# A change to a kernel

A Trainium2 kernel in raw Bass. Each change is traced through the code before it is run; then its result is given, and at the end why.

## The inputs

From the reference program:

~~~python
D_MODEL = 1024
BATCH = 1
SEQ = 512
DEPTH = 1
DEC_BATCH = 8
DEC_SEQ = 1
PAST_LEN = 4096
PAGE_SIZE = 128
N_META = 16
RWKV_WIDTH = D_MODEL // 2
RWKV_HEAD_DIM = 64
RWKV_HEADS = RWKV_WIDTH // RWKV_HEAD_DIM
DECAY_LORA = 64
AAA_LORA = 64
GATE_LORA = 128
SHIFT_WIDTH = 3 * RWKV_WIDTH + DECAY_LORA + AAA_LORA + GATE_LORA
LNX_EPS = 64e-5
RET_WIDTH = D_MODEL // 2
RET_HEADS = 4
RET_KEY_DIM = RET_WIDTH // RET_HEADS
RET_VAL_DIM = RET_WIDTH // RET_HEADS
RET_CHUNK = 128
ROPE_BASE = 10000.0
IN_WIDTH = SHIFT_WIDTH + 4 * RET_WIDTH + 2 * D_MODEL
N_GROUPS = 4
EXPERTS_PER_GROUP = 4
N_EXPERTS = N_GROUPS * EXPERTS_PER_GROUP
TOP_K = 2
EXPERT_FF = 256
RMS_EPS = 1e-6
kernel_name = "rwkv7_retention_hier_moe_step"
F32 = jnp.float32
_drawn_inputs = setup_inputs
def setup_inputs(seed: int = 0) -> dict:
    key = jax.random.key(seed)
    ks = jax.random.split(key, 40)
    n = lambda i, shape, s: jax.random.normal(ks[i], shape, F32) * s
    L = DEPTH
    return {
        'x_prompt': n(0, (BATCH, SEQ, D_MODEL), 1.0),
        'x_sample': n(1, (DEC_BATCH, DEC_SEQ, D_MODEL), 1.0),
        'state_wkv': n(2, (L, DEC_BATCH, RWKV_HEADS, RWKV_HEAD_DIM, RWKV_HEAD_DIM), 1.0),
        'state_shift': n(3, (L, DEC_BATCH, SHIFT_WIDTH), 1.0),
        'state_ret': n(4, (L, DEC_BATCH, RET_HEADS, RET_KEY_DIM, RET_VAL_DIM), 0.5),
        'meta_tokens': n(5, (N_META, D_MODEL), 1.0),
        'norm1_g': 1.0 + n(6, (L, D_MODEL), 0.05),
        'w_in': n(7, (L, D_MODEL, IN_WIDTH), D_MODEL ** -0.5),
        'shift_mu': jax.random.uniform(ks[8], (L, SHIFT_WIDTH), F32),
        'decay_w0': jax.random.uniform(ks[9], (L, RWKV_WIDTH), F32, -6.0, 1.0),
        'decay_up': n(10, (L, DECAY_LORA, RWKV_WIDTH), 0.1),
        'aaa_a0': n(11, (L, RWKV_WIDTH), 0.1),
        'aaa_up': n(12, (L, AAA_LORA, RWKV_WIDTH), 0.5 * AAA_LORA ** -0.5),
        'gate_up': n(13, (L, GATE_LORA, RWKV_WIDTH), GATE_LORA ** -0.5),
        'k_k': 0.85 + n(14, (L, RWKV_WIDTH), 0.05),
        'k_a': 1.0 + n(15, (L, RWKV_WIDTH), 0.05),
        'r_k': n(16, (L, RWKV_HEADS, RWKV_HEAD_DIM), 0.1),
        'lnx_w': 1.0 + n(17, (L, RWKV_WIDTH), 0.05),
        'lnx_b': n(18, (L, RWKV_WIDTH), 0.01),
        'w_branch_a': n(19, (L, RWKV_WIDTH, D_MODEL), RWKV_WIDTH ** -0.5),
        'w_branch_b': n(20, (L, RET_WIDTH, D_MODEL), RET_WIDTH ** -0.5),
        'w_out': n(21, (L, D_MODEL, D_MODEL), D_MODEL ** -0.5),
        'norm2_g': 1.0 + n(22, (L, D_MODEL), 0.05),
        'router_group_w': n(23, (L, D_MODEL, N_GROUPS), D_MODEL ** -0.5),
        'router_group_b': n(24, (L, N_GROUPS), 0.01),
        'router_expert_w': n(25, (L, D_MODEL, N_EXPERTS), D_MODEL ** -0.5),
        'router_expert_b': n(26, (L, N_EXPERTS), 0.01),
        'expert_w_gate': n(27, (L, N_EXPERTS, D_MODEL, EXPERT_FF), D_MODEL ** -0.5),
        'expert_w_up': n(28, (L, N_EXPERTS, D_MODEL, EXPERT_FF), D_MODEL ** -0.5),
        'expert_w_down': n(29, (L, N_EXPERTS, EXPERT_FF, D_MODEL), EXPERT_FF ** -0.5),
        'final_norm_g': 1.0 + n(30, (D_MODEL,), 0.05),
    }
def setup_inputs(seed=0):
    import zlib
    import numpy as np
    out = dict(_drawn_inputs(seed))
    spreads = {}
    factors = {'lnx_b': 5.41, 'router_group_b': 7.312, 'router_expert_b': 8.0}
    for name, (base, spread) in spreads.items():
        noise = np.random.default_rng([zlib.crc32(name.encode()), seed]).standard_normal(out[name].shape)
        drawn = base * np.exp(spread * noise) if base else spread * noise
        out[name] = jnp.asarray(drawn.astype(out[name].dtype))
    for name, factor in factors.items():
        out[name] = (out[name] * factor).astype(out[name].dtype)
    return out
~~~

## The kernel

This version passes the check below. Parts that the changes do not touch are left out, as marked.

~~~python
import math
from contextlib import ExitStack
import numpy as np
import concourse.bass as bass
from concourse import mybir
F32 = mybir.dt.float32
I32 = mybir.dt.int32
BF16 = mybir.dt.bfloat16
ALU = mybir.AluOpType
ACT = mybir.ActivationFunctionType
AX = mybir.AxisListType
P = 128
D = 1024
KD = D // P
META, SEQ, NB = 16, 512, 8
TP = META + SEQ
T = TP + NB
HT = T // 2
PAST = 4096
NP = 4
# ... lines 21 to 27 stand in the diff
NE, NG, EPG, FF = 16, 4, 4, 256
SLOTS = P
TT = (T + P - 1) // P
LASTT = T - (TT - 1) * P
# ... lines 32 to 35 left out
UNUSED = 4096
# ... lines 37 to 45 left out
for _name, _w in [("norm1_g", KD), ("mu", SHIFT_TILES), ("w0", NP), ("a0", NP), ("kk", NP), ("ka", NP),
                  ("rk", NP), ("lnw", NP), ("lnb", NP), ("norm2_g", KD)]:
    VEC[_name] = _n
    _n += _w
# ... lines 50 to 57 stand in the diff
    CON[_name] = (_n, _w)
    _n += _w
NCON = _n
NKEEP = CON["perm"][0]
NFIRST = CON["ones"][0] + P
def constants():
    t = np.zeros((P, NCON), np.float32)
    def put(name, a):
        o, w = CON[name]
        a = np.asarray(a, np.float32).reshape(a.shape[0], -1)
        t[:a.shape[0], o:o + w] = a
    p = np.arange(P)
    put("ident", np.eye(P))
    put("bones", (p[:, None] // 64 == p[None] // 64))
    put("ones", np.ones((P, P)))
    perm = np.zeros((P, P))
# ... lines 74 to 76 left out
    put("perm", perm)
    put("tri", p[:, None] < p[None])
    pos = np.concatenate([np.arange(TP), np.full(NB, PAST)]).astype(np.float32)
    inv = np.float32(10000.0) ** (-np.arange(64, dtype=np.float32) / np.float32(64))
    ang = (pos[None] * inv[p // 2][:, None]).astype(np.float32)
    put("cos", np.cos(ang))
    put("sin", np.sin(ang))
    lg = np.log(1.0 - 2.0 ** (-5.0 - np.arange(RH)))
    diff = np.arange(TP)[None] - p[:, None]
    put("dec", np.stack([np.where(diff >= 0, np.exp(np.maximum(diff, 0) * g), 0) for g in lg], 1))
    tok = np.arange(TT)[None, :] * P + p[:, None]
    put("dend", np.stack([np.where(tok < TP, np.exp(np.maximum(TP - 1 - tok, 0) * g), 0) for g in lg], 2))
    put("reset", np.broadcast_to(np.arange(TP) % C != 0, (P, TP)))
# ... lines 90 to 97 stand in the diff
    put("smask", (p[:, None] - META == np.arange(NB)[None]))
    put("tie", np.broadcast_to((np.arange(4)[None] < np.arange(4)[:, None]).reshape(-1), (P, 16)))
    put("valid", tok < T)
    put("slot", np.broadcast_to(np.arange(SLOTS), (P, SLOTS)))
    put("more", np.broadcast_to(np.arange(1, ROUNDS) * CAP, (P, ROUNDS - 1)))
    put("split", np.tile(np.stack(np.broadcast_arrays(p[:, None], np.arange(TT)[None] - UNUSED // P), 2), (1, 2, 1)))
    put("code", np.broadcast_to([CAP * place_of(e) for e in range(NE)], (P, NE)))
    put("edge", np.broadcast_to(np.arange(NPASS + 1) * P, (P, NPASS + 1)))
# ... lines 106 to 108 left out
for _h in range(RH):
    for _r in range(2):
        _js = [j for j in range(TT) if j * P < (_r + 1) * (TP // 2)]
        for _j in _js:
            _i0 = max(_r * (TP // 2), _j * P)
            RB.append((_h, _r, _j, _i0, (_r + 1) * (TP // 2), _j == _js[0], _j == _js[-1]))
PARTS = {"j_proj": 4, "j_bb": 2}
def order():
# ... lines 117 to 163 left out
    def take(n=1):
        out = []
        for _ in range(n):
            if fill:
                out.append(fill.pop(0))
            if small and budget[0] and (not fill or fill[0][0] == "pre" and fill[0][2] == 0):
                out.append(small.pop(0))
                budget[0] -= 1
        return out
    def whole():
        out = []
        while fill and not (fill[0][0] == "pre" and fill[0][2] == 0):
            out += take()
# ... lines 177 to 181 left out
    s += [("wk_prep", 0)] + take(8)
    for c, (_, w) in enumerate(CHUNKS):
        budget[0] = [0, 3, 3, 3, 3, 4, 4, 4, 4][c]
        if c == 6:
            small += [(k, p, 0) for k in ("j_mean", "j_var") for p in range(NP)]
        s += [("wk_a", c)] + take(3)
        if c + 1 < len(CHUNKS):
# ... lines 189 to 200 stand in the diff
    small[:] = []
    ba = [("j_ba", m, 0) for m in range(8)]
    for p in range(NP):
        s += [("j_mean", p, 1)] + take(PARTS["j_proj"])
# ... lines 205 to 230 left out
def hybrid_step(nc, I, O):
    with ExitStack() as ctx:
        E = ctx.enter_context
        sem_names = set()
        def sem(name):
            assert name not in sem_names
            sem_names.add(name)
            return E(nc.semaphore(name))
        NARENA = 51840
        arena = E(nc.sbuf_tensor("arena", [P, NARENA], F32))
        top = [0]
        def at(n, *dims, start=None):
            if start is None:
                start = top[0]
                top[0] += n
            assert start + n <= NARENA, (start, n)
            a = arena[:, start:start + n]
            if len(dims) == 2:
                return a.rearrange("p (a b) -> p a b", a=dims[0])
            if len(dims) == 3:
                return a.rearrange("p (a b c) -> p a b c", a=dims[0], b=dims[1])
            if len(dims) == 4:
                return a.rearrange("p (a b c d) -> p a b c d", a=dims[0], b=dims[1], c=dims[2])
            return a
        con = at(NKEEP)
        vec = at(NVEC)
        vec_end = top[0]
# ... lines 258 to 260 left out
        u_end = top[0]
# ... lines 262 to 264 left out
        base = top[0]
# ... lines 266 to 277 left out
        top1 = top[0]
        top[0] = base
# ... lines 280 to 291 left out
        raw0 = top[0]
        raw = at(2 * (T + 1), 2, T + 1)
        top[0] = raw0
        ep = at(2 * NP * (C + 1), 2, NP, C + 1)
        en = at(NP * C, NP, C)
# ... lines 297 to 307 stand in the diff
        stp = at(NP * C, NP, C)
        w_ba = at(KD * NP * P, KD, NP, P, start=raw0)
        ws = at(2048, NP, NB, 64)
        smp0 = top[0]
# ... lines 312 to 317 stand in the diff
        sh = at(SHIFT_TILES * 9, SHIFT_TILES, 9)
        eps = at(1)
        lnx_eps = at(1)
# ... lines 321 to 323 left out
        def cc(name, *dims, rows=P):
            o, w = CON[name]
            a = con[0:rows, o:o + w] if o < NKEEP else con1[0:rows, o - NKEEP:o - NKEEP + w]
            if len(dims) == 2:
                return a.rearrange("p (a b) -> p a b", a=dims[0])
            if len(dims) == 3:
                return a.rearrange("p (a b c) -> p a b c", a=dims[0], b=dims[1])
            return a
# ... lines 332 to 334 left out
        ident, bones, ones, perm = cc("ident"), cc("bones"), cc("ones"), cc("perm")
        psum = E(nc.psum_tensor("psum", [P, 4096], F32))
        def bank(b, n=512, rows=P):
            return psum[0:rows, 512 * b:512 * b + n]
# ... lines 339 to 374 left out
        s_tri = sem("s_tri")
        s_toks = sem("s_toks")
        s_px = sem("s_px")
        s_xl = sem("s_xl")
        s_pt = sem("s_pt")
        s_tt = sem("s_tt")
        s_pr = sem("s_pr")
# ... lines 382 to 387 stand in the diff
        s_sw = sem("s_sw")
        s_sld = sem("s_sld")
        s_smt = sem("s_smt")
# ... lines 391 to 403 left out
        def job_ps(step, n=HT, rows=P):
            return bank(JOBS[step] % 2, n, rows)
        def cols(hf):
# ... lines 407 to 412 stand in the diff
            return t0, w, slice(64 * s, 64 * s + 64), slice(64 * s, 64 * s + w)
        def bc(a, n):
            return a.unsqueeze(len(a.shape)).broadcast_to(list(a.shape) + [n])
        def pairs(a):
            return a.unsqueeze(1).broadcast_to([a.shape[0], NP] + list(a.shape[1:]))
        a0, a1, u_gone = base + KD * KD * P, base + KD * KD * P + 6144, vec_end + 6144
        we = [at(6144, start=x) for x in (a0, a1, base, mg0, vec_end, raw0 + 4096)]
        assert a0 + 6144 * 2 <= raw0 + 4096 and raw0 + 4096 + 6144 <= mg0
        w_gu = [x[:, 0:4096].rearrange("p (k f) -> p k f", k=KD) for x in we]
        w_dn = [x[:, 4096:6144].rearrange("p (f d) -> p f d", f=2) for x in we]
        x2t = at(TT * D, TT, D, start=raw0 + 4096)
        xf = at(TT * D, TT, D, start=vec_end)
        late = at(LATE * D, LATE, D, start=raw0 + 4096)
        top[0] = a1 + 6144
# ... lines 427 to 429 left out
        assert top[0] <= raw0 + 4096
# ... lines 431 to 436 left out
        top[0] = mg0 + 6144 + D
# ... lines 438 to 451 left out
        c_w, place, first, d_f, off, row = [at(2 * TT, 2, TT) for _ in range(6)]
        id_f = at(NPASS)
        slot_in = at(2 * NPASS, 2, NPASS)
        assert top[0] <= mg0 + 2 * KD * T
        top[0] = u_gone
        g_row = at(D)
        ug0 = top[0]
        ug = at(2 * D, 2, D)
        ue = at(2 * D, 2, KD, P)
        assert top[0] <= base
        top[0] = ug0
# ... lines 463 to 475 left out
        assert top[0] <= base, top[0] - base
# ... lines 477 to 638 left out
        def _(pe):
            mm = nc.tensor.matmul
# ... lines 641 to 645 left out
            def products(step, nk, rhs, part=None):
                kind, m, hf = step
                np_ = PARTS.get(kind)
                ps = job_ps(step) if part else open_job(step)
# ... lines 650 to 662 left out
            for step in STEPS:
                kind = step[0]
                if kind == "j_norm":
                    ps = open_job(step)
# ... lines 667 to 677 left out
                elif kind == "j_rope":
# ... lines 679 to 682 left out
                    ps = open_job(step)
                    mm(ps, perm, ret[:, j, cols(hf)], start=True, stop=True).then_inc(s_job, 1)
                elif kind in ("j_vt", "j_kt"):
# ... lines 686 to 688 left out
                    ps = bank(bank_of(step), 512, n)
# ... lines 690 to 694 left out
                    for h in range(RH):
                        src = ret[:, (8 if kind == "j_vt" else 4) + h, t * P:t * P + n]
                        last = nc.tensor.transpose(ps[:, h * P:(h + 1) * P], src, ident)
                    last.then_inc(s_job, 1)
                elif kind == "rs_a":
# ... lines 700 to 704 left out
                    for q in range(2):
                        last = mm(bank(4 + q), k_smp[0:LASTT, h, :], vb[0:LASTT, 4 * q:4 * q + 4, :],
                                  start=True, stop=True)
                    last.then_inc(s_rsp, 1)
                elif kind == "rs_b":
# ... lines 710 to 713 left out
                    for q in range(2):
                        last = mm(bank(6 + q)[32 * q:32 * q + NB], ret[:, h, TP:T], s_new[:, h, 4 * q:4 * q + 4, :],
                                  start=True, stop=True)
                    last.then_inc(s_roq, 1)
                elif kind == "j_ros":
# ... lines 719 to 721 left out
                    mm(job_ps(step, NB), o_smp[0:32 + NB, h, :], fold[0:32 + NB], start=True,
                       stop=True).then_inc(s_job, 1)
                elif kind == "j_score":
                    h, r, j, i0, i1, first, last_ = RB[step[1]]
                    n = min(P, TP - j * P)
                    open_job(step)
                    mm(job_ps(step, i1 - i0, n), ret[:, 4 + h, j * P:j * P + n], ret[:, h, i0:i1],
                       start=True, stop=True).then_inc(s_job, 1)
                elif kind == "att":
                    b = step[1]
                    h, r, j, i0, i1, first, last_ = RB[b]
                    n = min(P, TP - j * P)
# ... lines 734 to 737 left out
                    o0 = i0 - r * (TP // 2)
                    x = mm(bank(2 + g % 2)[:, o0:TP // 2], v_tok[0:n, j, h, :], sc[0:n, b % 3, 0:i1 - i0],
                           start=first, stop=last_)
                    x.then_inc(s_att, 1)
                elif kind == "j_rst":
                    h = step[1]
                    open_job(step)
                    for j in range(TT):
                        n = LASTT if j == TT - 1 else P
                        last = mm(job_ps(step, P), k_tok[0:n, j, h, :], v_tok[0:n, j, h, :], start=(j == 0),
                                  stop=(j == TT - 1))
                    last.then_inc(s_job, 1)
                elif kind == "j_orms":
                    ps = open_job(step)
                    pe.wait_ge(s_osq, step[1] + 1)
                    mm(ps, ones, tmp[:, step[1], cols(step[2])], start=True, stop=True).then_inc(s_job, 1)
                elif kind == "j_lora":
                    _, k, p, hf = step
                    ps = open_job(step)
                    pe.wait_ge(s_lin, 2)
                    rows = {"w": slice(0, 64), "a": slice(64, P), "g": slice(0, P)}[k]
                    w, x = (up_g, gd) if k == "g" else (up_wa, wad)
                    mm(ps, w[rows, p * P:(p + 1) * P], x[rows, cols(hf)], start=True, stop=True)\
                        .then_inc(s_job, 1)
                elif kind in ("j_kkn", "j_bon"):
                    _, p, hf = step
                    ps = open_job(step)
                    pe.wait_ge(s_kkt if kind == "j_kkn" else s_bont, p + 1)
                    mm(ps, bones, tmp[:, p, cols(hf)],
# ... lines 767 to 769 left out
                elif kind == "wk_a":
                    c = step[1]
                    t0, w, _, _ = wk(c, 0)
                    q = c % 2
                    pe.wait_ge(s_ab, c + 1)
                    if c:
# ... lines 776 to 782 stand in the diff
                    for i in range(2):
                        for p in range(NP):
                            for s in range(2):
                                _, _, full, part = wk(c, s)
# ... lines 787 to 797 stand in the diff
                        if i == 1:
                            pe.wait_ge(s_abp, c + 1)
                        for p in range(NP):
                            src = v_f[:, p, t0:t0 + w] if i == 0 else bkp[:, 0, p, 0:w]
                            last = nc.tensor.transpose(bank(b, 512, w)[:, p * P:(p + 1) * P], src, ident)
                        last.then_inc(s_px, 1)
                elif kind == "wk_k":
                    c = step[1]
                    _, w, _, _ = wk(c, 0)
                    pe.wait_ge(s_toks, 3 * c + 1)
                    for p in range(NP):
                        last = nc.tensor.transpose(bank(7, 512, w)[:, p * P:(p + 1) * P], bkp[:, 1, p, 0:w], ident)
                    last.then_inc(s_px, 1)
                elif kind == "wk_x":
                    _, c, b = step
                    l = LEVELS.index(b)
                    if b == 2:
# ... lines 815 to 841 stand in the diff
                    q = c % 2
                    pe.wait_ge(s_st, c + 1)
                    pe.wait_ge(s_toks, 3 * c + 3)
                    pe.wait_ge(s_tri, 3 * c + 3)
                    for p in range(NP):
                        for s in range(2):
                            _, w, full, part = wk(c, s)
                            mm(psum[part, 3072 + 64 * p:3072 + 64 * p + 64], ar[full, q, p, 0, 0:w], st[full, q, p, :],
                               start=True, stop=False)
                        for s in range(2):
                            _, w, full, part = wk(c, s)
                            last = mm(psum[part, 3072 + 64 * p:3072 + 64 * p + 64], kq[part, p, 0, 0:w],
                                      tok[part, 0, p, :], start=False, stop=True)
                    last.then_inc(s_psa, 1)
                elif kind == "wk_sa":
# ... lines 857 to 872 stand in the diff
                            mm(psum[full, 3584 + 64 * p:3584 + 64 * p + 64], tok[part, 1, p, :], sa[part, p, :],
                               start=True, stop=False)
                        for s in range(2):
                            _, w, full, part = wk(c, s)
                            last = mm(psum[full, 3584 + 64 * p:3584 + 64 * p + 64], tok[part, 2, p, :],
                                      tok[part, 0, p, :], start=False, stop=True)
                    last.then_inc(s_ps, 1)
                    for p in range(NP):
                        for s in range(2):
                            _, w, full, part = wk(c, s)
                            mm(psum[full, 3072 + 64 * p:3072 + 64 * p + w], st[full, q, p, :], ar[full, q, p, 1, 0:w],
                               start=True, stop=False)
                        for s in range(2):
                            _, w, full, part = wk(c, s)
                            mm(psum[full, 3072 + 64 * p:3072 + 64 * p + w], sa[part, p, :], ab[part, p, 1, 0:w],
                               start=False, stop=False)
                        for s in range(2):
                            _, w, full, part = wk(c, s)
                            last = mm(psum[full, 3072 + 64 * p:3072 + 64 * p + w], tok[part, 0, p, :],
                                      kq[part, p, 1, 0:w], start=False, stop=True)
                    last.then_inc(s_ps, 1)
                elif kind in ("j_sk", "j_sv", "j_sy"):
# ... lines 895 to 897 left out
                    mm(job_ps(step, 512), bones, (t2 if kind == "j_sv" else t1), start=True, stop=True)\
                        .then_inc(s_job, 1)
                elif kind in ("j_mean", "j_var"):
                    _, p, hf = step
                    ps = open_job(step)
                    if kind == "j_mean":
                        pe.wait_ge(s_y, 1 + (HT - 1) // C if hf == 0 else NCH)
# ... lines 905 to 908 left out
                    mm(ps, bones, (ly if kind == "j_mean" else tmp)[:, p, cols(hf)], start=True,
                       stop=True).then_inc(s_job, 1)
                elif kind in ("j_ba", "j_out"):
                    _, m, hf = step
                    w, nk, x = (w_ba, NP, ly) if kind == "j_ba" else (w_out, KD, merged)
                    ps = open_job(step)
# ... lines 915 to 920 left out
                    for k in range(nk):
                        last = mm(ps, w[:, m, k, :], x[:, k, cols(hf)], start=(k == 0), stop=(k == nk - 1))
                    last.then_inc(s_job, 1)
                elif kind == "tok":
# ... lines 925 to 930 left out
                    for q in range(2):
                        o = 1024 * (q + 1) + P * k
                        t = 2 * g + q
                        last = nc.tensor.transpose(psum[:, o:o + P], u[:, k, t * P:t * P + P], ident)
                    if k == KD - 1:
                        last.then_inc(d_x, 1)
                    if k % 4 == 3:
                        for i in range(4):
                            last = mm(bank(6 + g, HT)[32 * i:32 * i + 32], wr[:, k - 3 + i, :], u[:, k - 3 + i, cols(g)],
# ... lines 940 to 942 left out
                elif kind == "tok4":
                    for q in range(2):
                        job_read(pe, ("j_out", 6 + q, 1))
                    for k in range(KD):
                        last = nc.tensor.transpose(psum[0:LASTT, P * k:P * k + P], u[:, k, (TT - 1) * P:T], ident)
                    last.then_inc(d_x, 1)
                elif kind == "route":
                    pe.wait_ge(d_ltc, 2)
                    for t in range(TT):
                        n = rows_of(t)
                        last = mm(bank(6, 512, n)[:, 20 * t:20 * t + 20], logt[:, t * P:t * P + n], quad,
# ... lines 954 to 966 left out
        def _(act):
            own = [0]
            def run(ins, s=None):
                if s is None:
                    own[0] += 1
                    ins.then_inc(s_act, 1)
                    act.wait_ge(s_act, own[0])
                else:
                    ins.then_inc(s, 1)
# ... lines 976 to 979 left out
            for step in STEPS:
# ... lines 981 to 991 left out
                elif kind == "j_proj":
                    _, m, hf = step
                    job_done(act, step)
                    if m < SHIFT_TILES:
# ... lines 996 to 1001 left out
                        if hf:
                            job_read(act, ("j_proj", m, 0))
                            job_read(act, step)
                            f(sh[:, m, :], raw[:, i % 2, TP:TP + 9], s=s_raw)
# ... lines 1006 to 1018 left out
                elif kind == "j_ros":
                    job_done(act, step)
                    f(ret_o[:, step[1], TP:T], job_ps(step, NB), s=free)
                elif kind == "att":
                    b = step[1]
                    h, r, j, i0, i1, first, last_ = RB[b]
                    if last_:
                        g = 2 * h + r
                        act.wait_ge(s_att, b + 1)
                        f(ret_o[:, h, r * (TP // 2):(r + 1) * (TP // 2)], bank(2 + g % 2, TP // 2), s=s_atf[g % 2])
# ... lines 1029 to 1051 left out
                elif kind == "wk_prep":
                    c = step[1]
                    t0, w, _, _ = wk(c, 0)
# ... lines 1055 to 1063 left out
                elif kind in ("wk_a", "wk_k"):
# ... lines 1065 to 1067 left out
                    for i in (0, 1) if kind == "wk_a" else (2,):
                        act.wait_ge(s_px, 3 * c + i + 1)
                        for s in range(2):
                            _, w, full, part = wk(c, s)
                            src = bank(6 if i == 1 else 7, 512, w)\
                                .rearrange("t (p s k) -> t p s k", p=NP, s=2)[:, :, s, :]
                            nc.scalar.activation(tok[part, i, :, :], src, ACT.Copy).then_inc(s_toks if s else s_act, 1)
                            if s == 0:
                                own[0] += 1
# ... lines 1077 to 1087 stand in the diff
                    t0, w, _, _ = wk(c, 0)
                    act.wait_ge(s_ps, 2 * c + 2)
                    f(ly[:, :, t0:t0 + w], bank(6, 256).rearrange("t (p k) -> t p k", p=NP)[:, :, 0:w], s=s_y)
                elif step == ("sm_in", 0):
                    f(wsmp, ly[:, :, TP:T], ACT.Exp, scale=-DECAY, s=s_sw)
# ... lines 1093 to 1096 left out
                elif kind == "x2":
                    act.wait_ge(s_out, 16 * 5)
                    act.wait_ge(d_x, 1)
                    for t in range(2):
                        f(x2t[:, t, :], psum[:, 1024 * (t + 1):1024 * (t + 2)], s=d_xc)
# ... lines 1102 to 1112 left out
                elif kind == "route":
                    act.wait_ge(d_lt, 2)
                    f(logt[:, cols(1)], bank(7, HT), s=d_ltc)
                    src = [psum[:, 1024:2048], psum[:, 2048:3072], psum[0:LASTT, 0:1024]]
# ... lines 1117 to 1133 left out
        def _(dve):
# ... lines 1135 to 1137 left out
            def run(ins, s=None):
                s = s_dve if s is None else s
                counts[s.name] = counts.get(s.name, 0) + 1
                ins.then_inc(s, 1)
                if s.name in alone:
                    dve.wait_ge(s, counts[s.name])
            alone = {x.name for x in (s_dve, s_sq, s_eps, s_u, s_shift, s_kq, s_vb, s_sn, s_od, s_osq, s_ph, s_kkt,
                                      s_bont, s_ab, s_abp, s_tri, s_tt, s_st, s_smt, s_ws, s_on, s_xl, s_ys, s_vsd, s_ya,
                                      s_mg, d_wr, d_rc, d_ll, d_sel, d_n)}
            def tt(out, a, b, op=ALU.mult, s=None):
                run(v.tensor_tensor(out, a, b, op), s)
# ... lines 1149 to 1153 left out
            def decayed(c):
                _, w, _, _ = wk(c, 0)
                q = c % 2
                for i in range(2):
                    tt(bkp[:, i, :, 0:w], bk[:, q, i, :, 0:w], bc(ep[:, q, :, w], w), s=s_abp if i else None)
# ... lines 1159 to 1161 left out
            for step in STEPS:
# ... lines 1163 to 1203 left out
                elif kind == "j_kt":
                    t = step[1]
                    n = LASTT if t == TT - 1 else P
                    ps = bank(bank_of(step), 512, n).rearrange("p (h v) -> p h v", h=RH)
# ... lines 1208 to 1210 left out
                    tt(k_tok[0:n, t, :, :], ps, bc(cc("dend", TT, RH, rows=n)[:, t, :], P), s=free)
                elif kind == "rs_v":
                    h = step[1]
                    if h == 0:
                        run(v.memset(o_smp[0:32 + NB], 0.0))
                        tt(fold[0:32 + NB], ident[0:32 + NB, 0:NB], ident[0:32 + NB, 32:32 + NB], ALU.add)
# ... lines 1217 to 1220 left out
                    tt(vb[0:LASTT], v_tok[0:LASTT, TT - 1, h, :].unsqueeze(1).broadcast_to([LASTT, NB, P]),
                       bc(cc("smask", rows=LASTT), P), s=s_vb)
                elif kind == "rs_a":
                    h = step[1]
                    dve.wait_ge(s_rsp, h + 1)
                    stt(s_new[:, h].rearrange("p b v -> p (b v)"), s_new[:, h].rearrange("p b v -> p (b v)"),
                        GAMMA[h], psum[:, 2048:3072], ALU.mult, ALU.add, s=s_sn)
                elif kind == "rs_b":
                    h = step[1]
                    dve.wait_ge(s_roq, h + 1)
                    for q in range(2):
                        r = slice(32 * q, 32 * q + NB)
                        tt(o_diag[r], bank(6 + q)[r].rearrange("p (b v) -> p b v", b=NB // 2),
                           bc(ident[r, 36 * q:36 * q + NB // 2], P))
                        run(v.tensor_reduce(o_smp[r, h, :], o_diag[r].rearrange("p b v -> p v b"), AX.X, ALU.add),
                            s_od if q else None)
                elif kind == "j_score":
                    n_ = step[1]
                    h, r, j, i0, i1, first, last_ = RB[n_]
                    n = min(P, TP - j * P)
# ... lines 1241 to 1243 left out
                    d = cc("dec", RH, TP, rows=n)[:, h, i0 - j * P:i1 - j * P]
# ... lines 1245 to 1264 left out
                elif kind == "kk_in":
# ... lines 1266 to 1268 left out
                    run(v.tensor_tensor_scan(ly[:, p, 0:TP], cc("reset"), ly[:, p, 0:TP], 0.0, ALU.mult, ALU.add))
# ... lines 1270 to 1289 left out
                    tt(bon[:, p, cols(hf)], job_ps(step), v_f[:, p, cols(hf)], s=free)
                elif kind == "wk_prep":
                    c = step[1]
                    q = c % 2
                    t0, w, _, _ = wk(c, 0)
                    if c == 0:
                        run(v.memset(ep[:, :, :, 0:1], 1.0))
                        run(v.memset(st[:, 0], 0.0), s_st)
                    dve.wait_ge(s_e, 2 * c + 2)
                    if c >= 2:
                        dve.wait_ge(s_ps, 2 * c - 2)
                    x = slice(t0, t0 + w)
                    tt(bk[:, q, 0, :, 0:w], b_f[:, :, x], en[:, :, 0:w])
                    tt(bk[:, q, 1, :, 0:w], k_f[:, :, x], en[:, :, 0:w])
                    stt(ar[:, q, :, 0, 0:w], kk_f[:, :, x], -1.0, ep[:, q, :, 0:w], ALU.mult, ALU.mult)
                    tt(ar[:, q, :, 1, 0:w], r_f[:, :, x], ep[:, q, :, 1:w + 1], s=s_ab)
# ... lines 1306 to 1311 left out
                elif kind == "wk_a":
                    c = step[1]
                    t0, w, _, _ = wk(c, 0)
                    dve.wait_ge(s_pab, c + 1)
                    if c:
# ... lines 1317 to 1335 stand in the diff
                elif kind == "wk_t":
                    _, c, b = step
# ... lines 1338 to 1346 stand in the diff
                    _, w, _, _ = wk(c, 0)
                    tt(stp, st[:, q], bc(ep[:, q, :, w], C))
                    dve.wait_ge(s_ps, 2 * c + 1)
                    tt(st[:, 1 - q], bank(7, 256).rearrange("t (p k) -> t p k", p=NP), stp, ALU.add, s=s_st)
# ... lines 1351 to 1355 left out
                elif kind in ("sm_in", "j_sk", "j_sv", "sm_y", "j_sy"):
                    p = step[1]
                    def tok_bc(a):
                        return bc(a[:, p, TP:T], 64)
                    w_, a1, a2 = ws[:, p], t1, t2
                    eye = cc("eye").unsqueeze(1).broadcast_to([P, NB, 64])
                    if kind == "sm_in":
# ... lines 1363 to 1366 left out
                        tt(a2, eye, tok_bc(v_f), s=s_smt)
# ... lines 1368 to 1370 left out
                    else:
                        ps = job_ps(step, 512).rearrange("k (b v) -> k b v", b=NB)
                        job_done(dve, step)
                        if kind == "j_sk":
                            tt(a1, ps, tok_bc(b_f), s=free)
                            job_read(dve, step)
                            tt(w_, w_, a1, ALU.subtract)
                        elif kind == "j_sv":
                            tt(a1, ps, tok_bc(k_f), s=free)
                            job_read(dve, step)
                            tt(w_, w_, a1, ALU.add, s=s_ws)
                        else:
                            tt(a2, ps, eye, s=free)
                            job_read(dve, step)
                            run(v.tensor_reduce(ly[:, p, TP:T], a2, AX.X, ALU.add), s_ys)
# ... lines 1386 to 1415 left out
                elif kind == "rt_in":
                    run(v.memset(eps2[:, :], EPS))
                    run(v.tensor_scalar(lost[:, :], cc("valid"), -4096.0, 4096.0, ALU.mult, ALU.add))
# ... lines 1419 to 1421 left out
                    run(v.tensor_copy(trib[:, :], cc("tri")))
                    run(v.tensor_copy(oneb[:, :], ones))
# ... lines 1424 to 1426 left out
                    tt(quad, ident[:, 0:20], ident[:, 32:52], ALU.add)
                    for i in range(2, 4):
                        tt(quad, quad, ident[:, 32 * i:32 * i + 20], ALU.add)
# ... lines 1430 to 1492 left out
        with nc.Fori(0, rounds) as r:
# ... lines 1494 to 1496 left out
            with nc.Block() as block:
# ... lines 1498 to 1592 left out
                def _(pe):
                    mm = nc.tensor.matmul
# ... lines 1595 to 1677 left out
                def _(act):
# ... lines 1679 to 1689 left out
                    def rows_out(e):
# ... lines 1691 to 1696 left out
                        a(yo[:, e % 2, :], psum[:, o:o + 1024], ACT.Copy, scale=w_s[:, e:e + 1]).then_inc(q_yo, 1)
# ... lines 1698 to 1757 left out
                    def tt(out, x, y, op, s):
                        v.tensor_tensor(out, x, y, op).then_inc(s, 1)
# ... lines 1760 to 1764 left out
                    def run(ins):
                        steps[0] += 1
                        ins.then_inc(q_dv, 1)
                        at_least(dve, q_dv, NDV, steps[0])
# ... lines 1769 to 1911 left out
~~~

## The check

Each version is built for the chip and then run in the instruction-level simulator with its race detector on. The run must end, and the outputs must be finite and agree with the reference within bounds. A version can fail by a data race, a semaphore race, a deadlock, NaN or inf, wrong values, a read of memory that it has not written, or a refusal by the build. The simulator fills memory that was never written with NaN and refuses most reads of bytes that still belong to an earlier tile.

## Change 1, to the kernel above

~~~diff
--- before.py
+++ after.py
@@ -21,7 +21,8 @@
 RH = 4
 C = 64
 CHUNKS = [(c * C, min(C, TP - c * C)) for c in range((TP + C - 1) // C)]
-LEVELS = [1, 2, 4, 8, 16, 32]
+H = 32
+LEVELS = [1, 2, 4, 8, 16]
 DECAY = math.exp(-0.5)
 EPS = 1e-6
 LNX_EPS = 64e-5
@@ -50,8 +51,8 @@
 NVEC = _n
 CON = {}
 _n = 0
-for _name, _w in [("ident", P), ("bones", P), ("ones", P), ("tri", P), ("reset", TP), ("lev", len(LEVELS) * C),
-                  ("lev0t", C), ("eye", C), ("ai", 2 * C), ("tie", 16),
+for _name, _w in [("ident", P), ("bones", P), ("ones", P), ("tri", P), ("reset", TP), ("lev", len(LEVELS) * H),
+                  ("lev0", 2 * H), ("eyeh", H), ("eye", C), ("ai", 2 * C), ("tie", 16),
                   ("valid", TT), ("slot", SLOTS), ("more", ROUNDS - 1), ("split", 4 * TT),
                   ("code", NE), ("edge", NPASS + 1),
                   ("perm", P), ("smask", NB), ("cos", T), ("sin", T), ("dec", RH * TP), ("dend", TT * RH)]:
@@ -90,8 +91,10 @@
     row, col = p % 64, np.arange(C)
     def half(b, r, c):
         return (r // (2 * b) == c // (2 * b)) & (r // b % 2 == 1) & (c // b % 2 == 0)
-    put("lev", np.stack([half(b, row[:, None], col[None]) for b in LEVELS], 1))
-    put("lev0t", half(1, col[None], row[:, None]))
+    rowh, colh = p % H, np.arange(H)
+    put("lev", np.stack([half(b, rowh[:, None], colh[None]) for b in LEVELS], 1))
+    put("lev0", np.stack([half(1, rowh[:, None], colh[None]), half(1, colh[None], rowh[:, None])], 1))
+    put("eyeh", rowh[:, None] == colh[None])
     put("eye", row[:, None] == col[None])
     strict, incl = row[:, None] < col[None], row[:, None] <= col[None]
     put("ai", np.stack([strict, incl], 1))
@@ -189,12 +192,17 @@
             s += [("wk_prep", c + 1)]
         for b in LEVELS[1:]:
             if b < w:
-                s += [("wk_x", c, b)] + take(1) + [("wk_t", c, b)]
+                s += [("wk_x", c, b)]
+                if 2 * b >= min(w, H):
+                    s += [("wk_r", c)]
+                s += take(1) + [("wk_t", c, b)]
                 if b == 2:
                     s += [("wk_k", c)]
                 s += take(1)
-        s += [("wk_r", c)] + take(1) + [("wk_sa", c)] + take(1) + [("wk_s", c)]
-        s += take(1)
+        s += [("wk_sa", c)] + take(1)
+        if w > H:
+            s += [("wk_y", c)] + take(1) + [("wk_sb", c)] + take(1)
+        s += [("wk_s", c)] + take(1)
     s += whole()
     budget[0] = len(small)
     s += small
@@ -297,11 +305,12 @@
         ar = at(2 * NP * 2 * C, 2, NP, 2, C)
         bk = at(2 * 2 * NP * C, 2, 2, NP, C)
         bkp = at(2 * NP * C, 2, NP, C)
-        tp = at(2 * NP * C, 2, NP, C)
+        tp = at(2 * NP * H, 2, NP, H)
         ab = at(NP * 2 * C, NP, 2, C)
         kq = at(NP * 2 * C, NP, 2, C)
         tok = at(3 * NP * C, 3, NP, C)
-        xl = at(NP * C, NP, C)
+        xl = at(NP * H, NP, H)
+        y1 = at(NP * C, NP, C)
         rr = at(NP * C, NP, C)
         sa = at(NP * C, NP, C)
         st = at(2 * NP * C, 2, NP, C)
@@ -312,6 +321,7 @@
         t1 = at(512, NB, 64)
         t2 = at(512, NB, 64)
         wsmp = at(NP * NB, NP, NB)
+        top[0] = max(top[0], raw0 + 4096 + 6144)
         mg0 = top[0]
         merged = at(KD * T, KD, T)
         sga = at(KD * T, KD, T)
@@ -382,6 +392,8 @@
         s_rr = sem("s_rr")
         s_psa = sem("s_psa")
         s_sa = sem("s_sa")
+        s_py = sem("s_py")
+        s_y1 = sem("s_y1")
         s_ps = sem("s_ps")
         s_st = sem("s_st")
         s_y = sem("s_y")
@@ -407,6 +419,10 @@
             return slice(hf * HT, (hf + 1) * HT)
         NCH = len(CHUNKS)
         NLEV = [sum(1 for b in LEVELS[1:] if b < w) for _, w in CHUNKS]
+        def tiles_of(c):
+            w = CHUNKS[c][1]
+            return [(p, s, d, slice(64 * s + H * d, 64 * s + H * d + min(w, H)), slice(H * d, H * d + min(w, H)))
+                    for p in range(NP) for s in range(2) for d in range(2) if H * d < w]
         LEV0 = [sum(NLEV[:c]) for c in range(NCH)]
         def wk(c, s):
             t0, w = CHUNKS[c]
@@ -776,7 +792,8 @@
                         pe.wait_ge(s_tri, 3 * c)
                         pe.wait_ge(s_tt, LEV0[c])
                         pe.wait_ge(s_rr, c)
-                        pe.wait_ge(s_sa, c)
+                        pe.wait_ge(s_sa, 2 * c)
+                        pe.wait_ge(s_y1, c)
                         pe.wait_ge(s_st, c + 1)
                         pe.wait_ge(s_y, c)
                         pe.wait_ge(s_toks, 3 * c)
@@ -787,11 +804,15 @@
                                 o = psum[part, 1024 + 512 * i + 128 * p:1024 + 512 * i + 128 * p + 128]\
                                     .rearrange("p (a b) -> p a b", a=2)[:, :, 0:w]
                                 mm(o, bk[full, q, i, p, 0:w], ar[full, q, p, :, 0:w], start=True, stop=True)
-                    for p in range(NP):
-                        for s in range(2):
-                            _, _, full, part = wk(c, s)
-                            last = mm(psum[part, 2048 + 64 * p:2048 + 64 * p + w], ar[full, q, p, 0, 0:w],
-                                      bk[full, q, 0, p, 0:w], start=True, stop=True)
+                    n = min(w, H)
+                    for p, s, d, g, rd in tiles_of(c):
+                        full = slice(64 * s, 64 * s + 64)
+                        mm(psum[g, 2048 + H * p:2048 + H * p + n], ar[full, q, p, 0, rd], bk[full, q, 0, p, rd],
+                           start=True, stop=True)
+                    for p, s, d, g, rd in tiles_of(c):
+                        full = slice(64 * s, 64 * s + 64)
+                        last = mm(psum[g, 2176 + H * p:2176 + H * p + n], bk[full, q, 0, p, rd], ar[full, q, p, 0, rd],
+                                  start=True, stop=True)
                     last.then_inc(s_pab, 1)
                     for i in range(2):
                         b = 7 - i
@@ -815,27 +836,23 @@
                         pe.wait_ge(s_tri, 3 * c + 2)
                     else:
                         pe.wait_ge(s_tt, LEV0[c] + l - 1)
-                    for p in range(NP):
-                        for s in range(2):
-                            _, w, full, part = wk(c, s)
-                            last = mm(psum[part, 2048 + 64 * p:2048 + 64 * p + w], ab[part, p, 0, 0:w],
-                                      tp[part, 0, p, 0:w], start=True, stop=True)
+                    n = min(CHUNKS[c][1], H)
+                    for p, s, d, g, rd in tiles_of(c):
+                        last = mm(psum[g, 2304 + H * p:2304 + H * p + n], ab[g, p, 0, rd], tp[g, 0, p, 0:n],
+                                  start=True, stop=True)
                     last.then_inc(s_pt, 1)
                 elif kind == "wk_t":
                     _, c, b = step
                     l = LEVELS.index(b)
                     pe.wait_ge(s_xl, LEV0[c] + l)
-                    if 2 * b < CHUNKS[c][1]:
-                        for p in range(NP):
-                            for s in range(2):
-                                _, w, full, part = wk(c, s)
-                                mm(psum[part, 2560 + 64 * p:2560 + 64 * p + w], tp[part, 1, p, 0:w],
-                                   xl[part, p, 0:w], start=True, stop=True)
-                    for p in range(NP):
-                        for s in range(2):
-                            _, w, full, part = wk(c, s)
-                            last = mm(psum[part, 2816 + 64 * p:2816 + 64 * p + w], xl[part, p, 0:w],
-                                      tp[part, 1, p, 0:w], start=True, stop=True)
+                    n = min(CHUNKS[c][1], H)
+                    if 2 * b < n:
+                        for p, s, d, g, rd in tiles_of(c):
+                            mm(psum[g, 2560 + H * p:2560 + H * p + n], tp[g, 1, p, 0:n], xl[g, p, 0:n],
+                               start=True, stop=True)
+                    for p, s, d, g, rd in tiles_of(c):
+                        last = mm(psum[g, 2688 + H * p:2688 + H * p + n], xl[g, p, 0:n], tp[g, 1, p, 0:n],
+                                  start=True, stop=True)
                     last.then_inc(s_pr, 1)
                 elif kind == "wk_r":
                     c = step[1]
@@ -857,16 +874,32 @@
                     c = step[1]
                     pe.wait_ge(s_tt, LEV0[c] + NLEV[c])
                     pe.wait_ge(s_rr, c + 1)
-                    for p in range(NP):
-                        for s in range(2):
-                            _, w, full, part = wk(c, s)
-                            last = mm(psum[part, 3328 + 64 * p:3328 + 64 * p + 64], tp[part, 1, p, 0:w],
-                                      rr[part, p, :], start=True, stop=True)
+                    n = min(CHUNKS[c][1], H)
+                    for p, s, d, g, rd in tiles_of(c):
+                        if d == 0:
+                            last = mm(psum[g, 3328 + 64 * p:3328 + 64 * p + 64], tp[g, 1, p, 0:n], rr[g, p, :],
+                                      start=True, stop=True)
+                    last.then_inc(s_psa, 1)
+                elif kind == "wk_y":
+                    c = step[1]
+                    pe.wait_ge(s_sa, 2 * c + 1)
+                    for p, s, d, g, rd in tiles_of(c):
+                        if d == 0:
+                            last = mm(psum[64 * s + H:64 * s + 64, 2816 + 64 * p:2816 + 64 * p + 64], ab[g, p, 0, H:C],
+                                      sa[g, p, :], start=True, stop=True)
+                    last.then_inc(s_py, 1)
+                elif kind == "wk_sb":
+                    c = step[1]
+                    pe.wait_ge(s_y1, c + 1)
+                    for p, s, d, g, rd in tiles_of(c):
+                        if d == 1:
+                            last = mm(psum[g, 3328 + 64 * p:3328 + 64 * p + 64], tp[g, 1, p, :], y1[g, p, :],
+                                      start=True, stop=True)
                     last.then_inc(s_psa, 1)
                 elif kind == "wk_s":
                     c = step[1]
                     q = c % 2
-                    pe.wait_ge(s_sa, c + 1)
+                    pe.wait_ge(s_sa, 2 * c + (2 if CHUNKS[c][1] > H else 1))
                     for p in range(NP):
                         for s in range(2):
                             _, w, full, part = wk(c, s)
@@ -1077,11 +1110,11 @@
                         act.wait_ge(s_act, own[0])
                 elif kind == "wk_r":
                     c = step[1]
-                    act.wait_ge(s_psa, 2 * c + 1)
+                    act.wait_ge(s_psa, 3 * c + 1)
                     f(rr, bank(6, 256).rearrange("t (p k) -> t p k", p=NP), s=s_rr)
-                elif kind == "wk_sa":
+                elif kind in ("wk_sa", "wk_sb"):
                     c = step[1]
-                    act.wait_ge(s_psa, 2 * c + 2)
+                    act.wait_ge(s_psa, 3 * c + (2 if kind == "wk_sa" else 3))
                     f(sa, psum[:, 3328:3584].rearrange("t (p k) -> t p k", p=NP), s=s_sa)
                 elif kind == "wk_s":
                     c = step[1]
@@ -1317,19 +1350,20 @@
                         dve.wait_ge(s_ps, 2 * c)
                     b2 = bank(2).rearrange("t (p a k) -> t p a k", p=NP, a=2)
                     ai = pairs(cc("ai", 2, C)[:, :, 0:w])
-                    tt(tp[:, 1, :, 0:w], b2[:, :, 0, 0:w], pairs(cc("lev0t")[:, 0:w]))
-                    tt(tp[:, 0, :, 0:w], bank(4, 256).rearrange("t (p k) -> t p k", p=NP)[:, :, 0:w],
-                       pairs(cc("lev", 6, C)[:, 0, 0:w]))
-                    for i in range(2):
-                        tt(tp[:, i, :, 0:w], tp[:, i, :, 0:w], pairs(cc("eye")[:, 0:w]), ALU.add, s=s_tri if i else None)
+                    n = min(w, H)
+                    tt(tp[:, :, :, 0:n], bank(4, 256).rearrange("t (a p k) -> t a p k", a=2, p=NP)[:, :, :, 0:n],
+                       cc("lev0", 2, H)[:, :, 0:n].unsqueeze(2).broadcast_to([P, 2, NP, n]))
+                    tt(tp[:, :, :, 0:n], tp[:, :, :, 0:n],
+                       cc("eyeh")[:, 0:n].unsqueeze(1).unsqueeze(1).broadcast_to([P, 2, NP, n]), ALU.add, s=s_tri)
                     tt(ab[:, :, :, 0:w], b2[:, :, :, 0:w], ai, s=s_tri)
                 elif kind == "wk_x":
                     _, c, b = step
                     l = LEVELS.index(b)
                     _, w, _, _ = wk(c, 0)
                     dve.wait_ge(s_pt, LEV0[c] + l)
-                    tt(xl[:, :, 0:w], bank(4, 256).rearrange("t (p k) -> t p k", p=NP)[:, :, 0:w],
-                       pairs(cc("lev", 6, C)[:, l, 0:w]), s=s_xl)
+                    n = min(w, H)
+                    tt(xl[:, :, 0:n], psum[:, 2304:2432].rearrange("t (p k) -> t p k", p=NP)[:, :, 0:n],
+                       pairs(cc("lev", 5, H)[:, l, 0:n]), s=s_xl)
                     if b == 2:
                         tt(kq[:, :, :, 0:w], bank(3).rearrange("t (p a k) -> t p a k", p=NP, a=2)[:, :, :, 0:w],
                            pairs(cc("ai", 2, C)[:, :, 0:w]), s=s_tri)
@@ -1338,9 +1372,15 @@
                     l = LEVELS.index(b)
                     _, w, _, _ = wk(c, 0)
                     dve.wait_ge(s_pr, LEV0[c] + l)
-                    f0 = 0 if 2 * b < w else 1
-                    ps = bank(5).rearrange("t (a p k) -> t a p k", a=2, p=NP)
-                    tt(tp[:, f0:2, :, 0:w], ps[:, f0:2, :, 0:w], tp[:, f0:2, :, 0:w], ALU.add, s=s_tt)
+                    n = min(w, H)
+                    f0 = 0 if 2 * b < n else 1
+                    ps = bank(5, 256).rearrange("t (a p k) -> t a p k", a=2, p=NP)
+                    tt(tp[:, f0:2, :, 0:n], ps[:, f0:2, :, 0:n], tp[:, f0:2, :, 0:n], ALU.add, s=s_tt)
+                elif kind == "wk_y":
+                    c = step[1]
+                    dve.wait_ge(s_rr, c + 1)
+                    dve.wait_ge(s_py, c + 1)
+                    tt(y1, psum[:, 2816:3072].rearrange("t (p k) -> t p k", p=NP), rr, ALU.add, s=s_y1)
                 elif kind == "wk_s":
                     c = step[1]
                     q = c % 2
~~~

### Trace

1. Hunks in order.
- `H = 32`; `LEVELS` loses 32.
- `CON`: `lev` is 5*32 wide, `lev0t` becomes `lev0` (2*32), and `eyeh` is new.
- `constants()` fills these.
- `order()`: `wk_r` moves before the last `wk_t`; `wk_y` and `wk_sb` are new for w > 32.
- Arena: `tp` and `xl` are halved, `y1` is new, and `mg0` gets a floor.
- New semaphores `s_py`, `s_y1`; new `tiles_of`.
- PE `wk_a`: new waits, and 32-wide products into bank 4 (2048, 2176).
- PE `wk_x` (2304), `wk_t` (2560, 2688), `wk_sa` (3328), `wk_y` (2816), `wk_sb` (3328); `wk_s` waits on a new count.
- ACT: `s_psa` counts of 3c; `wk_sb` copies `sa`.
- DVE: `wk_a`, `wk_x`, `wk_t` are narrowed; `wk_y` is added.

2. Step list. `TP` = 528, so chunks 0..7 have w=64 and chunk 8 has w=16. With w=64 the levels are 2, 4, 8, 16. `2 * b >= min(w, H)` holds only at 16, so there is one `wk_r`. With w=16 the levels are 2, 4, 8; it holds only at 8, again once. `wk_y` and `wk_sb` appear for chunks 0..7. `NLEV` is 4 eight times, then 3; `LEV0[8]` = 32.

3. Constants. Partition `p % 32` is the local token for each 32-row block. `lev0[0]` masks row odd, column even, and multiplies the product with `ar` stationary: out[i, j] = L. `lev0[1]` is its transpose and multiplies the product with `bk` stationary: L^T. `half` on (P,1) and (1,32) arrays broadcasts to [P,32], and the stacks match the widths 160 and 64. `NKEEP` is still the start of `perm`. No printed line still uses `lev0t`.

4. Space. The constants shrink from 448 to 256 columns, so everything after them moves down by 192. From `raw0`: ep 520, en 256, ar 1024, bk 1024, bkp 512, tp 256, ab 512, kq 512, tok 768, xl 128, y1 256, rr 256, sa 256, st 512, stp 256 = 7048. Then ws gives 9096, and t1, t2, wsmp give 10152. The assertion `raw0 + 4096 + 6144 <= mg0` needs 10240, and the new `top[0] = max(...)` supplies exactly that. Before the change the sum was 10280, so the arena total falls by 232 columns (928 bytes). The other printed asserts compare addresses that move together.

5. Aliases. Does the 128-column shift put a live buffer under another view? `w_ba` covers `raw0..+4096` and still meets the same `tp`/`ab` family. `x2t` ends at 9216 and now touches the head of `t1` (9096). The first two tiles of `x2t` are written by ACT at `x2`, behind `act.wait_ge(d_x, 1)`, which comes after the sample steps; the last tile, the one that touches `t1`, is written by ACT later still, at `route`. `late` starts at +4096 with an unseen `LATE`; if it is 3 it ends at 7168, past the new `ws` start of 7048 but not past the old 7176. Its loading lines and the waits on them are left out, so this stays a residual risk.

6. Algebra. `ab[j, i]` is L^T, strictly upper. `wk_x` gives L·T per diagonal block, the mask keeps level b, and `wk_t` adds T·X and its transpose. At b=16, f0=1 updates only T^T, which is all that `wk_sa` uses. `wk_sa`: sa_top = T00·rr_top. `wk_y`: lhsT `ab[g, p, 0, H:C]` with rhs `sa[g]` gives L10·sa_top on partitions 64s+32. `y1` adds `rr`, and `wk_sb` multiplies by T11. This is correct forward substitution.

7. Tile positions. `wk_a` has K=64 at rows 64s and outputs 32 wide at 64s+32d; `wk_y` has rows 64s and output 64s+32. Starts are 0/32/64/96. The Trainium skill's PSUM page says that different row tiles must not write one bank and quadrant together. Within each new group a quadrant has one row tile. Between groups on bank 5, the last `wk_t` is separated from `wk_y` by `s_tt`, `s_psa`, `s_sa`. On bank 6, `wk_r` (K=64) and `wk_sa` (K=32) are separated by `pe.wait_ge(s_rr, c + 1)`.

8. Semaphore counts. `s_psa`: wk_r, wk_sa, wk_sb, so 3 per full chunk. At c=0 ACT waits 1, 2, 3; at c=4, 13, 14, 15; at c=8, 25 and 26 against 24+2. `s_sa`: 2 per full chunk; `wk_s` waits 2c+2, and 17 at c=8. `wk_a` at c=8 waits 16, met by chunks 0..7. `s_y1` and `s_py` reach 8, and `wk_a` at c=8 waits 8. `s_tri`: one from the merged identity add, one from `ab`, one from `kq`: still 3, and `wk_x` at b=2 waits 3c+2. Each has one incrementing engine.

9. Moved `wk_r`. It needs `s_toks` 3c+3, met by `wk_k` after b=2, and `s_tri` 3c+3, met by DVE in `wk_x` b=2. Both precede it at b=16 and at b=8. `s_st` c+1 comes from the previous `wk_s`. There is no cycle: ACT copies `rr` without needing the last `wk_t`.

10. Overwrites. `rr` is rewritten by ACT at c+1 after PE `wk_r`, which follows `pe.wait_ge(s_y1, c)` in `wk_a`; so DVE has finished reading `rr`. `sa` is fully rewritten at `wk_sb` behind `s_psa` 3c+3, after PE finished `wk_y`; its top rows get the same values, as bank 6 columns 256..511 in those quadrants are untouched. `y1` is rewritten only after a later `s_py`. `s_y1` is not in `alone`, but only PE reads `y1`.

11. Engines against banks. DVE reads bank 4 in `wk_x` after `s_pt`; PE returns to bank 4 after `s_tt`. DVE `wk_y` reads bank 5 after `s_py`, while PE waits for `s_y1` before `wk_sb`. In-place `tp` on DVE: the first `tt` uses `s_dve`, which is in `alone`, so the second waits.

12. Whole-partition reads. Are all the bytes written at c=0? `f(sa, psum[:, 3328:3584]...)` at `wk_sa` also reads partitions 32..63 and 96..127, which its own matmuls skip. Rows 32..63 come from the bank 6 transposes of `wk_a` (64 rows, 512 columns). Rows 96..127 need an earlier writer of bank 6. DVE `wk_y` reads bank 5 columns 256..511 on rows 0..31 and 64..95 too; `rs_a` writes bank 5 on all 128 partitions if it comes earlier. `j_vt`/`j_kt` write 128 rows by 512 columns through `bank_of`, which is left out and differs in form from `job_ps`. The writer of bank 6 rows 96..127 is therefore not shown. The copied values are never consumed: `wk_sb` rewrites those rows before `wk_s`.

13. Last chunk. `n` = 16 and `tiles_of` yields d=0 only. DVE reads partitions beyond 16 in banks 4 and 5, stale but written in chunks 0..7. `wk_s` uses rows 64s..64s+15 of `sa`, all fresh.

14. Weighing. Counts, algebra, tile positions and overwrites all close. The riskiest access is the `wk_sa` copy of rows 96..127 at c=0, whose earlier writer lies in omitted lines and whose values the `wk_sb` copy replaces; the shifted `ws` beside `late` ranks next. Nothing printed establishes a fault, so the forecast is a pass, with an unwritten PSUM read as the main alternative.

Verdict before the run: it passes the check (chance of passing: 69 in 100).

### Result

The version read memory that it had not written, or went out of bounds.

~~~text
RuntimeError: Attempt to read data for psum tensor psum (id: 1) accessed memory that's partially uninitialized
~~~

## Trying a fix

Step 12 found this: the `psum` read is likely either `f(sa, psum[:, 3328:3584]...)` on rows 96..127 or the `y1` add on rows 0..31 and 64..95. Each read must shrink to the rows its products wrote, so no left-out writer matters.

~~~diff
--- before.py
+++ after.py
@@ -1116,5 +1116,8 @@
                     c = step[1]
                     act.wait_ge(s_psa, 3 * c + (2 if kind == "wk_sa" else 3))
-                    f(sa, psum[:, 3328:3584].rearrange("t (p k) -> t p k", p=NP), s=s_sa)
+                    for s in range(2):
+                        o = 64 * s + (H if kind == "wk_sb" else 0)
+                        run(nc.scalar.activation(sa[o:o + H], psum[o:o + H, 3328:3584].rearrange("t (p k) -> t p k", p=NP),
+                                                 ACT.Copy), s_sa if s else None)
                 elif kind == "wk_s":
                     c = step[1]
@@ -1381,5 +1384,8 @@
                     dve.wait_ge(s_rr, c + 1)
                     dve.wait_ge(s_py, c + 1)
-                    tt(y1, psum[:, 2816:3072].rearrange("t (p k) -> t p k", p=NP), rr, ALU.add, s=s_y1)
+                    for s in range(2):
+                        g = slice(64 * s + H, 64 * s + 64)
+                        tt(y1[g], psum[g, 2816:3072].rearrange("t (p k) -> t p k", p=NP), rr[g], ALU.add,
+                           s=s_y1 if s else None)
                 elif kind == "wk_s":
                     c = step[1]
~~~

Each copy or add now reads one 32-row block that its own products filled. The first of each pair is waited for through `s_act` or `s_dve`, and only the second raises `s_sa` or `s_y1`, so all counts stay. In the last chunk rows 16..31 are stale but written in chunks 0..7. The remaining risk is a fault hidden so far, such as the shifted `ws` beside `late` or a race on the arena. Chance of passing: 80 in 100.

The patched version passed the check.

The run confirms that reads kept to each product's own 32-row blocks clear the fault; the patched version was not run on a chip. It does not show which of the two reads was refused, since both hunks ran together. Bank 5 is written on all 128 partitions by `rs_a`, whose place in the step list stands in left-out lines, and bank 6 rows 32..63 by the transposes of `wk_a`; that bank 6 rows 96..127 were still unwritten is inferred from the message and the passing patch. The patch cures the fault and keeps the whole change. It gives up the single `sa` copy and the single `y1` add: each becomes two instructions, with a wait between them.

## Why change 1 failed

The rule comes from the check: a read of memory never written can fail a version, even if its value is never used. Before the change, the old `wk_sa` loop over `part` wrote columns 3328..3583 on all 128 rows in a full chunk, and the old `wk_t` did the same for columns 2816..3071. Full-height reads there needed no other writer. By the code, a chip would copy leftovers that reach no result (not run).

The trace in hindsight. Step 12 reached the exact reads and then let them go: "The copied values are never consumed". That answers whether results change, not whether the check refuses the read. It also let "The writer of bank 6 rows 96..127 is therefore not shown" stand as neutral, though the diff had just removed the printed writer of those rows.

Step 14 repeated the error with "Nothing printed establishes a fault". It ranked the `wk_sa` copy as the riskiest access, yet forecast a pass without finding a writer to replace the one removed. The space sums in step 4 (7048, 10152, 928 bytes) and the counts in step 8 (25, 26, 17) recount correctly. The `late` overlap raised in step 5 was never shown to be a fault: the patched version keeps that layout and passes.

To carry over. When a matmul group writes only some partitions while its PSUM reader, old or new, covers the full height, list who first writes each remaining quadrant and column of that read; an unused result does not excuse the read under this check.
